# A change to a kernel

A Trainium2 kernel in Tile for eight cores. Each change is traced through the code before it is run; then its result is given, and at the end why.

## The inputs

From the reference program:

~~~python
D_MODEL = 2048
BATCH = 1
SEQ = 512
DEPTH = 1
D_MIX = D_MODEL
NSA_HEADS = 16
NSA_KV_GROUPS = 4
NSA_REP = NSA_HEADS // NSA_KV_GROUPS
HEAD_DIM = 64
NSA_WIDTH = NSA_HEADS * HEAD_DIM
GMLP_WIDTH = D_MIX - NSA_WIDTH
GMLP_GROUPS = 8
GMLP_GROUP_DIM = GMLP_WIDTH // GMLP_GROUPS
GMLP_CHUNK = 128
CMP_BLOCK = 32
CMP_STRIDE = 16
CMP_HIDDEN = 256
SEL_BLOCK = 64
SEL_TOPK = 16
WINDOW = 512
Q_BLOCK = 128
N_BRANCH = 3
Q_COLS = NSA_WIDTH
KV_COLS = NSA_KV_GROUPS * HEAD_DIM
GATE_COLS = NSA_HEADS * N_BRANCH
IN_COLS = Q_COLS + 6 * KV_COLS + GATE_COLS + 2 * GMLP_WIDTH
D_FF = 5632
CONV_WIDTH = 3
NORM_EPS = 1e-6
LN_EPS = 1e-5
NEG_BIG = -1e30
SEL_BIG = 1e9
kernel_name = "hybrid_nsa_gmlp_convffn"
_drawn_inputs = setup_float32
def setup_float32(seed: int = 0) -> dict:
    key = jax.random.key(0)
    ks = jax.random.split(key, 18)
    f32 = jnp.float32
    nrm = lambda k, shape, s: jax.random.normal(k, shape, f32) * s
    return {
        "x": nrm(ks[0], (BATCH, SEQ, D_MODEL), 1.0),
        "attn_norm_w": 1.0 + nrm(ks[1], (D_MODEL,), 0.02),
        "w_in": nrm(ks[2], (D_MODEL, IN_COLS), D_MODEL ** -0.5),
        "q_norm_w": 1.0 + nrm(ks[3], (HEAD_DIM,), 0.02),
        "k_norm_w": 1.0 + nrm(ks[4], (N_BRANCH, HEAD_DIM), 0.02),
        "cmp_pos": nrm(ks[5], (2, CMP_BLOCK, HEAD_DIM), 0.1),
        "cmp_w1": nrm(ks[6], (2, CMP_BLOCK * HEAD_DIM, CMP_HIDDEN), (CMP_BLOCK * HEAD_DIM) ** -0.5),
        "cmp_w2": nrm(ks[7], (2, CMP_HIDDEN, HEAD_DIM), CMP_HIDDEN ** -0.5),
        "gmlp_ln_w": 1.0 + nrm(ks[8], (GMLP_WIDTH,), 0.02),
        "gmlp_ln_b": nrm(ks[9], (GMLP_WIDTH,), 0.02),
        "spatial_w": nrm(ks[10], (GMLP_GROUPS, GMLP_CHUNK, GMLP_CHUNK), 0.5 * GMLP_CHUNK ** -0.5),
        "spatial_b": 1.0 + nrm(ks[11], (GMLP_GROUPS, GMLP_CHUNK), 0.1),
        "w_out": nrm(ks[12], (D_MIX, D_MODEL), D_MIX ** -0.5),
        "ffn_norm_w": 1.0 + nrm(ks[13], (D_MODEL,), 0.02),
        "w_up": nrm(ks[14], (D_MODEL, 2 * D_FF), D_MODEL ** -0.5),
        "conv_w": nrm(ks[15], (CONV_WIDTH, 2 * D_FF), CONV_WIDTH ** -0.5),
        "conv_b": nrm(ks[16], (2 * D_FF,), 0.02),
        "w_down": nrm(ks[17], (D_FF, D_MODEL), D_FF ** -0.5),
    }
def setup_float32(seed=0):
    import zlib
    import numpy as np
    out = dict(_drawn_inputs(seed))
    spreads = {}
    factors = {'attn_norm_w': 4.316,
     'q_norm_w': 8.0,
     'k_norm_w': 8.0,
     'gmlp_ln_w': 8.0,
     'gmlp_ln_b': 8.0,
     'ffn_norm_w': 4.065,
     'conv_b': 4.262}
    for name, (base, spread) in spreads.items():
        noise = np.random.default_rng([zlib.crc32(name.encode()), seed]).standard_normal(out[name].shape)
        drawn = base * np.exp(spread * noise) if base else spread * noise
        out[name] = jnp.asarray(drawn.astype(out[name].dtype))
    for name, factor in factors.items():
        out[name] = (out[name] * factor).astype(out[name].dtype)
    return out
def setup_inputs():
    return {k: jnp.asarray(v).astype(jnp.bfloat16) for k, v in setup_float32(0).items()}
~~~

## The kernel

This version passes the check below. Parts that the changes do not touch are left out, as marked.

~~~python
import numpy as np
import concourse.bass as bass
from concourse import mybir
AF = mybir.ActivationFunctionType
ALU = mybir.AluOpType
AX = mybir.AxisListType
BF = mybir.dt.bfloat16
F16 = mybir.dt.float16
F32 = mybir.dt.float32
EIGHT = ("core_a", "core_b", "hbm")
NEG = -1e30
def input_shard_spec():
    return {
        "w_out": (None, EIGHT),
        "w_down": (None, EIGHT),
        "spatial_w": (EIGHT, None, None),
        "spatial_b": (EIGHT, None),
        "gmlp_ln_w": (EIGHT,),
        "gmlp_ln_b": (EIGHT,),
        "ffn_norm_w": (EIGHT,),
    }
def _consts():
# ... lines 23 to 38 left out
    kc = np.zeros((64, 128), np.float32)
    ks[0] = 1
    kw[1] = 1
    kc[2] = 1
# ... lines 43 to 52 left out
    pair = (p[:, None] % 64 == p[None, :] % 64).astype(np.float32)
    qrows = qrows.reshape(8, 2, 2, 512).transpose(0, 2, 1, 3).reshape(16, 1024)
    return pair, par, cb, ident.astype(np.float16), ident, krows, qrows
def kernel(tc, ins, outs):
    nc = tc.nc
    V, S, G, PE, SP = nc.vector, nc.scalar, nc.gpsimd, nc.tensor, nc.sync
# ... lines 59 to 64 left out
    ):
        def T(pool, shape, dt, name, **kw):
            return pool.tile(shape, dt, name=name, **kw)
        def PA(shape, dt=F32, tag="A"):
            ctr[0] += 1
            tot = 512 if dt == F32 else 1024
            t = ps.tile([128, tot], dt, name=f"ps{ctr[0]}", tag=tag)
            v = t[:, : int(np.prod(shape[1:]))]
            if len(shape) == 3:
                v = v.rearrange("p (a b) -> p a b", a=shape[1])
            if len(shape) == 4:
                v = v.rearrange("p (a b c) -> p a b c", a=shape[1], b=shape[2])
            return v
        def W(shape, dt, name, bufs=2, pool=None):
            ctr[0] += 1
            return (pool or wk).tile(shape, dt, name=f"{name}_{ctr[0]}", tag=name, bufs=bufs)
        mix = T(per, [128, 8, 4, 256], BF, "mix")
        mixA = [mix[:, :, 0], mix[:, :, 1]]
        mixB = [mix[:, :, 2], mix[:, :, 3]]
        x1g = [T(per, [128, 8, 2, 256], BF, f"x1g{h}") for h in range(2)]
        lng = T(per, [128, 8, 8], F32, "lng")
        ssg = [T(per, [128, 8, 2], F32, f"ssg{h}") for h in range(2)]
# ... lines 87 to 95 left out
        ag2 = [ag2t[:], mix[0:64, :, 3]]
        shared = [mix] + x1g + [lng] + ssg + [ag0t] + ag1t + [ag2t]
        wo = T(per, [128, 16, 256], BF, "wo")
        wu1 = T(per, [128, 16, 768], BF, "wu1")
        cb = T(per, [128, 1408], BF, "cb")
        id16 = T(per, [128, 128], F16, "id16")
        id32 = T(per, [128, 128], F32, "id32")
        ones32 = T(per, [128, 128], F32, "ones32")
        onesb = T(per, [128, 2], BF, "onesb")
        half_neg = T(per, [128, 8], F32, "half_neg")
        vr1 = T(per, [128, 128], BF, "vr1")
        vr2 = T(per, [128, 128], BF, "vr2")
        vc1 = T(per, [128, 64], F32, "vc1")
        vc2 = T(per, [128, 64], F32, "vc2")
        identb, mask_t = cb[:, 0:128], cb[:, 128:256]
        trim, tcm, mct = cb[:, 256:768], cb[:, 768:896], cb[:, 896:1408]
        x = ins["x"]
        win = ins["w_in"].rearrange("(k p) n -> p k n", p=128)
        pid = SP.partition_id()
        grp = pid // 2
# ... lines 116 to 122 left out
        d_qr = nc.inline_tensor(c_qr)
        par = pid % 2
        vslot = (V.partition_id() // 2) * 2
        early_cm = tc.sbuf_pool(name="early", bufs=1)
        early = early_cm.__enter__()
        wi = T(early, [128, 16, 582], BF, "wi")
        w1 = T(early, [128, 16, 256], BF, "w1")
        xTs = [
            x1g[i][:].rearrange("p r t c -> p (r t c)").bitcast(F16).rearrange("p (t k) -> p t k", k=8) for i in range(2)
        ]
        xo = T(early, [128, 1024], BF, "xo")
        xoT = [T(early, [128, 64, 8], F16, f"xoT{i}") for i in range(2)]
        pair = T(early, [128, 128], F32, "pair")
        def ld(dst, src):
            SP.dma_start(out=dst, in_=src)
        def wi_load(lo, off, n):
            ld(wi[:, :, lo : lo + n], win[:, :, bass.ds(off, n)])
        for i in range(2):
            ld(xo[64 * i : 64 * i + 64, :], x[0, bass.ds(pid * 64, 64), 1024 * i : 1024 * i + 1024])
        S.dma_start(out=id16[:], in_=d_i16[:, :])
        S.dma_start(out=vr1[0:16, :], in_=ins["attn_norm_w"].rearrange("(r c) -> r c", c=128))
        S.dma_start(out=pair[:], in_=d_pair[:, :])
        V.memset(half_neg[:], -0.5)
        QA = T(wk, [128, 2, 512], F16, "QA")
        QB = T(wk, [128, 2, 512], F16, "QB")
        KS = T(wk, [128, 512], F16, "KS")
        KW = T(wk, [128, 512], F16, "KW")
        KC = T(wk, [128, 128], F16, "KC")
        w2 = T(wk, [128, 2, 64], BF, "w2")
        spw = T(wk, [128, 128], BF, "spw")
        lnb_bc = T(wk, [128, 128], BF, "lnb_bc")
        sb_bc = T(wk, [128, 128], BF, "sb_bc")
        xs = T(per, [128, 4, 256], BF, "xs")
        def gld(dst, src):
            G.dma_start(out=dst, in_=src)
        wi_load(0, grp * 64 + par * 256 + 1536, 64)
        wi_load(64, grp * 64 + par * 256 + 2048, 64)
        wi_load(128, grp * 64 + par * 256 + 1024, 64)
        gpid = G.partition_id()
        gpar = gpid % 2
        gld(vr1[16:32, :], ins["cmp_pos"].rearrange("i (c l) d -> (i c) (l d)", l=2)[bass.ds(gpar * 16, 16), :])
        for i in range(2):
            cs = slice(64 * i, 64 * i + 64)
            gld(vr1[32:33, cs], ins["q_norm_w"].rearrange("(o d) -> o d", o=1))
            gld(vr1[33:34, cs], ins["k_norm_w"][1 + i : 2 + i, :])
            gld(vr1[34:35, cs], ins["k_norm_w"][0:1, :])
        gld(vr1[35:36, :], ins["gmlp_ln_w"].rearrange("(o d) -> o d", o=1))
        gld(vr1[36:38, :], d_par[bass.ds(gpar * 2, 2), :])
        gld(vr1[38:40, :], ins["ffn_norm_w"].rearrange("(r c) -> r c", c=128))
        G.memset(QA[64:128], 0.0)
        G.memset(QB[0:64], 0.0)
        G.memset(KC[0:64, :], 0.0)
        G.memset(ones32[:], 1.0)
        G.memset(onesb[:], 1.0)
        def gate(ap):
            ld(scr[0:1, ntok[0] : ntok[0] + 1], ap if ap.dtype == BF else ap.bitcast(BF)[:, 0:1])
            ntok[0] += 1
        scr = T(per, [128, 64], BF, "scr")
        ntok = [0]
        last = []
        def bulk(dst, src):
            if len(last) >= 2:
                prev = last.pop(0)
# ... lines 186 to 223 left out
        def late_small():
            for w in range(4):
                src = ins["conv_w"][w] if w < 3 else ins["conv_b"]
                for half in range(2):
                    a = src[bass.ds(pid * 704 + 5632 * half, 640)].rearrange("(r c) -> r c", c=128)
                    ld(vr2[w * 11 + half * 5 : w * 11 + half * 5 + 5, :], a)
                    a = src[bass.ds(pid * 704 + 5632 * half + 640, 64)].rearrange("(o c) -> o c", o=1)
                    ld(vr2[w * 11 + 10 : w * 11 + 11, 64 * half : 64 * half + 64], a)
            ld(id32[:], d_i32[:, :])
# ... lines 233 to 235 left out
        cc = cc_cm.__enter__()
        sem = iter(cc.sems)
        def bcast(dst, src, pat):
            s = next(sem)
            inc = cc.remote_dma_broadcast_einops(dst, src, remote_sem=s, repeat=pat)
            return lambda: cc.wait_inc(s, inc, acquire=[dst])
        def rsqrt(dst, ss, scale, eps, n, name):
            m_ = W([128, 8], F32, "rs_" + name)
            V.tensor_scalar(m_[:, 0:n], ss, scale, eps, ALU.mult, ALU.add)
            G.tensor_tensor(dst, m_[:, 0:n], half_neg[:, 0:n], ALU.pow)
        anw = T(per, [128, 16], F32, "anw")
        pan = PA([128, 16], F32, tag="B")
        PE.matmul(pan[:, 0:16], vr1[0:16, :], id16[0:16, 0:16], start=True, stop=True)
        V.tensor_copy(anw[:], pan[:, 0:16])
        ss2 = T(early, [128, 2], F32, "ss2")
        xj = T(early, [128, 1024], BF, "xj")
        S.activation(xj[:, 0:512], xo[:, 0:512], AF.Square, accum_out=ss2[:, 0:1])
        V.tensor_tensor_reduce(
            out=xj[:, 512:1024], in0=xo[:, 512:1024], in1=xo[:, 512:1024], op0=ALU.mult, op1=ALU.add,
            scale=1.0, scalar=0.0, accum_out=ss2[:, 1:2],
        )
        ss = T(early, [128, 1], F32, "ss1")
        V.tensor_tensor(ss[:], ss2[:, 0:1], ss2[:, 1:2], ALU.add)
        psx = PA([128, 2], tag="B")
        PE.matmul(psx[:, 0:1], pair[:], ss[:], start=True, stop=True)
        xr = T(early, [128, 1], F32, "xr")
        rsqrt(xr[:], psx[:, 0:1], 1.0 / 2048, 1e-6, 1, "x")
        xd = T(early, [128, 128], F16, "xd")
        V.tensor_scalar(xd[:], id16[:], xr[:, 0:1], None, ALU.mult)
        w_x = []
        for q in range(2):
            p_ = PA([128, 4, 2, 64], tag="A")
            for j in range(4):
                k = 4 * q + j
                PE.matmul(
                    p_.rearrange("p k i t -> p k (i t)")[:, j], xo[:, k * 128 : k * 128 + 128], xd[:], start=True, stop=True
                )
            for i in range(2):
# ... lines 274 to 291 left out
        CX = T(early, [128, 512], F16, "CX")
        VT = T(wk, [128, 4, 2, 65], F16, "VT")
        V.memset(VT[:], 1.0)
        VC = T(wk, [128, 65], F16, "VC")
# ... lines 296 to 300 left out
        gat = T(wk, [128, 4, 6], F32, "gat")
# ... lines 302 to 310 left out
        kcx = T(early, [64, 96], F16, "kcx")
        V.memset(kcx[:], 0.0)
        def blk_x(b, k):
            return xTs[k // 8][:, b * 128 : b * 128 + 128, k % 8]
        def proj_x(h):
            p_ = PA([128, 2, 192])
            pxs[h] = p_
            for i in range(2):
                for k in range(16):
                    PE.matmul(p_[:, i], blk_x(2 * h + i, k), wi[:, k, 0:192], start=k == 0, stop=k == 15)
        def proj_q(h):
            p_ = PA([128, 2, 134])
            pqs[h] = p_
            for i in range(2):
                for k in range(16):
                    PE.matmul(p_[:, i], blk_x(2 * h + i, k), wi[:, k, 192:326], start=k == 0, stop=k == 15)
        def diags(r):
            out_ = []
            for i in range(4):
                t = W([128, 128], F16, "qkd", 4)
                V.tensor_scalar(t[:], id16[:], r[:, i : i + 1], None, ALU.mult)
                out_.append(t)
            return out_
        def stats(src):
            sq = W([128, 2, 128], BF, "qksq", 2, early)
            S.activation(sq[:], src, AF.Square)
            ss_ = W([128, 4], F32, "qkss")
            V.tensor_reduce(ss_[:], sq[:].rearrange("p b (a d) -> p (b a) d", d=64), AX.X, ALU.add)
            r = W([128, 4], F32, "qkr")
            rsqrt(r[:], ss_[:], 1.0 / 64, 1e-6, 4, "qk")
            return r
        def chain_x(h):
            hs = slice(h * 256, h * 256 + 256)
            p_ = pxs[h]
            r = stats(p_[:, :, 0:128])
            tx = W([128, 2, 128], F16, "tokx", 2, early)
            S.copy(tx[:], p_[:, :, 0:128])
            tcx = W([128, 2, 128], F16, "tokc", 2, early)
            for i in range(2):
                V.tensor_copy(tcx[:, :, 64 * i : 64 * i + 64], p_[:, :, 128:192])
            d = diags(r)
            pk = PA([128, 4, 128], tag="B")
            for x_ in range(2):
                for i in range(2):
                    PE.matmul(pk[:, 2 * x_ + i], tx[:, i], d[2 * i + x_][:], start=True, stop=True)
            kp = W([128, 2, 128], F32, "kp", 2, early)
            for x_ in range(2):
                rows = slice(64 * x_, 64 * x_ + 64)
                V.tensor_scalar(kp[rows], pk[rows, 2 * x_ : 2 * x_ + 2], kcol[rows, 0:1], None, ALU.mult)
            V.scalar_tensor_tensor(pay[:, 2 * h : 2 * h + 2], p_[:, :, 0:128], vc1[:, 36:37], kp[:], ALU.mult, ALU.add)
            pc = PA([128, 2, 128], tag="B")
            for i in range(2):
                PE.matmul(pc[:, i], tcx[:, i], id16[:], start=True, stop=True)
            S.copy(CX[:, hs], pc.rearrange("p b t -> p (b t)"))
# ... lines 365 to 382 left out
        def kv_in(h):
            hs = slice(h * 256, h * 256 + 256)
            V.tensor_copy(KS[0:64, hs], kvg[h][0:64, bass.ds(vslot, 1), :].rearrange("p o c -> p (o c)"))
            V.tensor_copy(KW[64:128, hs], kvg[h][64:128, bass.ds(vslot, 1), :].rearrange("p o c -> p (o c)"))
            V.tensor_copy(
                VT[:, 2 * h : 2 * h + 2, :, 0:64],
                kvg[h][:, bass.ds(vslot + 1, 1), :].rearrange("p o (b a d) -> p (o b) a d", b=2, a=2),
            )
        def gates():
            g = gat[:].rearrange("p b c -> p (b c)")
            V.tensor_scalar(g, g, 0.5, 0.5, ALU.mult, ALU.add)
        def proj_v():
            p_ = PA([128, 4, 128])
            for b in range(4):
                for k in range(16):
                    PE.matmul(p_[:, b], blk_x(b, k), wi[:, k, 326:454], start=k == 0, stop=k == 15)
                S.activation(vg[:, b], p_[:, b], AF.Gelu_apprx_tanh, accum_out=lns[:, b, 0:1])
                j_ = W([128, 512], BF, "sj", 1)[:, 0:128]
                V.tensor_tensor_reduce(
                    out=j_, in0=vg[:, b], in1=vg[:, b], op0=ALU.mult, op1=ALU.add, scale=1.0, scalar=0.0,
                    accum_out=lns[:, b, 1:2],
                )
        def proj_u():
            p_ = PA([128, 512])
            for k in range(16):
                PE.matmul(p_, wi[:, k, 454:582], xTs[k // 8][:, :, k % 8], start=k == 0, stop=k == 15)
            S.activation(uT[:], p_, AF.Gelu_apprx_tanh)
        def compress():
# ... lines 411 to 430 left out
            pk = PA([128, 64], tag="B")
            for ct in range(2):
                PE.matmul(pk, hidT[:, ct, :], w2[:, ct], start=ct == 0, stop=ct == 1)
            V.tensor_copy(kct[:, 0:64], pk)
            V.tensor_copy(kcx[0:32, 32:96], pk[0:32, :])
            j_ = W([128, 64], F32, "kcj", 1)
            ss = W([128, 1], F32, "kcss")
            S.activation(j_[:], pk, AF.Square, accum_out=ss[:])
            r = W([128, 1], F32, "kcr")
            rsqrt(r[:], ss[:], 1.0 / 64, 1e-6, 1, "kc")
            d = W([128, 128], F16, "qkd", 4)
            V.tensor_scalar(d[:], id16[:], r[:, 0:1], None, ALU.mult)
            pt = PA([128, 128], tag="B")
            PE.matmul(pt, kct[:], d[:], start=True, stop=True)
            V.tensor_scalar(kcx[0:64, 0:32], pt[0:64, 0:32], vc1[0:64, 34:35], None, ALU.mult)
        def cc_in():
            V.tensor_copy(KC[0:64, 0:32], ccg[:, bass.ds(vslot, 1), 0:32].rearrange("p o c -> p (o c)"))
            V.tensor_copy(VC[0:32, 0:64], ccg[0:32, bass.ds(vslot + 1, 1), 32:96].rearrange("p o c -> p (o c)"))
        oT = [T(wk, [128, 256], BF, f"oT{h}") for h in range(2)]
        mt = [T(wk, [128, 2, 2, 128], F16, f"mt{h}") for h in range(2)]
        for h in range(2):
            V.memset(mt[h][:], 0.0)
        mx = [T(wk, [128, 2, 2, 3], F32, f"mx{h}") for h in range(2)]
        KQ = ((KS, QA), (KW, QB))
        def att_s(h):
            for a in range(2):
                for i in range(2):
                    b = 2 * h + i
                    bs = slice(b * 128, b * 128 + 128)
                    nk = (b + 1) * 128
                    for br, (K, Q) in enumerate(KQ):
                        p_ = PA([128, 512], tag="B")
                        PE.matmul(p_[:, 0:nk], Q[:, a, bs], K[:, 0:nk], start=True, stop=True)
                        j_ = W([128, 512], BF, "sj", 1)
                        V.tensor_tensor_reduce(
                            out=j_[:, 0:nk], in0=p_[:, 0:nk], in1=trim[:, 512 - nk : 512], op0=ALU.add, op1=ALU.max,
                            scale=1.0, scalar=-3e38, accum_out=mx[h][:, a, i, br : br + 1],
                        )
        def att_sc(h):
            p_ = PA([128, 4, 32], tag="B")
            for a in range(2):
                for i in range(2):
                    b = 2 * h + i
                    bs = slice(b * 128, b * 128 + 128)
                    PE.matmul(p_[:, 2 * a + i], QA[:, a, bs], KC[:, 0:32], start=True, stop=True)
            t = W([128, 4, 32], F32, "scm", 1)
            tm = tcm[:, h * 64 : h * 64 + 64]
            for a in range(2):
                V.tensor_tensor(
                    t[:, 2 * a : 2 * a + 2].rearrange("p i n -> p (i n)"),
                    p_[:, 2 * a : 2 * a + 2].rearrange("p i n -> p (i n)"), tm, ALU.add,
                )
            V.tensor_reduce(mx[h][:, :, :, 2].rearrange("p a i -> p (a i)"), t[:], AX.X, ALU.max)
        def att_t(h):
            hs = slice(h * 256, h * 256 + 256)
            V.tensor_scalar(mt[h][:, :, :, 64:67], mx[h][:], -60000.0, -1.0, ALU.max, ALU.mult)
            V.tensor_scalar(mt[h][:, :, :, 0:3], mx[h][:], -60000.0, -1.0, ALU.max, ALU.mult)
            pm = PA([128, 4, 128], F16, tag="B")
            for a in range(2):
                for i in range(2):
                    PE.transpose(pm[:, 2 * a + i], mt[h][:, a, i], id16[:])
            V.tensor_copy(QA[64:67, :, hs], pm[64:67].rearrange("p (a i) q -> p a (i q)", a=2))
            V.tensor_copy(QB[0:3, :, hs], pm[0:3].rearrange("p (a i) q -> p a (i q)", a=2))
        PT = {}
        def att_e(h):
# ... lines 496 to 521 left out
            for a in range(2):
                PE.matmul(p_[:, a], KC[:], QA[:, a, hs], start=True, stop=False)
                PE.matmul(p_[:, a], identb, mct[:, hs], start=False, stop=True)
            pt = W([128, 2, 256], F16, "PTc", 1)
            S.activation(pt[:], p_, AF.Exp)
            PT[h, 2] = pt
        def att_o(h):
            for i in range(2):
                b = 2 * h + i
                po = PA([128, 6, 65], tag="B")
                for a in range(2):
                    PE.matmul(po[:, 3 * a], PT[h, 2][:, a, i * 128 : i * 128 + 128], VC[:], start=True, stop=True)
                    for br in range(2):
                        for j in range(b + 1):
                            if j < 2 * h + 1:
                                l = PT[h, a, br][:, j, i * 128 : i * 128 + 128]
                            else:
                                l = PT[h, a, br][:, j, 0:128]
                            PE.matmul(po[:, 3 * a + 1 + br], l, VT[:, j, br], start=j == 0, stop=j == b)
                cf = W([128, 6], F32, "cf")
                V.tensor_scalar(cf[:], po[:, :, 64], 1e-30, None, ALU.max)
                V.reciprocal(cf[:], cf[:])
                V.tensor_tensor(cf[:], cf[:], gat[:, b], ALU.mult)
                o1 = W([128, 6, 64], F16, "o1", 1)
                V.tensor_tensor(o1[:], po[:, :, 0:64], cf[:].unsqueeze(2).broadcast_to((128, 6, 64)), ALU.mult)
                o2 = W([128, 2, 64], F16, "o2")
                ov = o1[:].rearrange("p (a r) d -> p a r d", a=2)
                V.tensor_tensor(o2[:], ov[:, :, 0], ov[:, :, 1], ALU.add)
                V.tensor_tensor(o2[:], o2[:], ov[:, :, 2], ALU.add)
                pT = PA([128, 128], F16, tag="B")
                PE.transpose(pT, o2[:].rearrange("p a d -> p (a d)"), id16[:])
                S.copy(oT[h][:, i * 128 : i * 128 + 128], pT)
        wT = T(wk, [128, 128], F16, "wT")
        GC = T(wk, [128, 128], F32, "GC")
        def gmlp_setup():
            sm = W([128, 128], F16, "spm", 1)
            G.affine_select(sm[:], spw[:], pattern=[[-1, 128]], base=0, channel_multiplier=1, compare_op=ALU.is_ge, fill=0.0)
            p_ = PA([128, 128], F16, tag="B")
            PE.transpose(p_, sm[:], id16[:])
            V.tensor_copy(wT[:], p_)
            p2 = PA([128, 128], tag="B")
            PE.matmul(p2, lnb_bc[:], wT[:], start=True, stop=True)
            V.tensor_tensor(GC[:], p2, sb_bc[:], ALU.add)
        bT = [T(wk, [128, 256], BF, f"bT{h}") for h in range(2)]
        def gmlp():
            st = W([128, 8], F32, "lst")
            V.tensor_reduce(st[:], lng[:].rearrange("p r c -> p c r"), AX.X, ALU.add)
            s3 = st[:].rearrange("p (b s) -> p b s", s=2)
            mu = W([128, 4], F32, "mu")
            V.tensor_scalar(mu[:], s3[:, :, 0], 1.0 / 1024, None, ALU.mult)
            mu2 = W([128, 4], F32, "mu2")
            V.tensor_tensor(mu2[:], mu[:], mu[:], ALU.mult)
            var = W([128, 4], F32, "var")
            V.scalar_tensor_tensor(var[:], s3[:, :, 1], 1.0 / 1024, mu2[:], ALU.mult, ALU.subtract)
            r = W([128, 4], F32, "lr")
            rsqrt(r[:], var[:], 1.0, 1e-5, 4, "ln")
            p_ = PA([128, 4, 128], tag="B")
            for b in range(4):
                vh = W([128, 128], F16, "vh")
                V.tensor_scalar(vh[:], vg[:, b], mu[:, b : b + 1], r[:, b : b + 1], ALU.subtract, ALU.mult)
                PE.matmul(p_[:, b], vh[:], wT[:], start=True, stop=True)
            t = W([128, 4, 128], F16, "gt", 1)
            V.scalar_tensor_tensor(
                t[:], p_, vc1[:, 35:36], GC[:].unsqueeze(1).broadcast_to((128, 4, 128)), ALU.mult, ALU.add
            )
            for h in range(2):
                V.tensor_tensor(
                    bT[h][:], t[:, 2 * h : 2 * h + 2].rearrange("p a b -> p (a b)"), uT[:, 256 * h : 256 * h + 256], ALU.mult
                )
        x1r = [T(per, [128, 2, 256], BF, f"x1r{h}") for h in range(2)]
        x1w = [T(wk, [128, 2, 256], BF, f"x1w{h}") for h in range(2)]
        sst = [T(wk, [128, 2], F32, f"sst{h}") for h in range(2)]
        def wout(h):
            p_ = PA([128, 2, 256])
            for ct in range(2):
                cs = slice(ct * 128, ct * 128 + 128)
                for R in range(8):
                    PE.matmul(p_[:, ct], wo[:, 8 + R, cs], mixB[h][:, R], start=R == 0, stop=False)
                for i in range(2):
                    PE.matmul(p_[:, ct, i * 128 : i * 128 + 128], xs[:, 2 * h + i, cs], identb, start=False, stop=False)
                for R in range(8):
                    PE.matmul(p_[:, ct], wo[:, R, cs], mixA[h][:, R], start=False, stop=R == 7)
                V.tensor_scalar(x1w[h][:, ct], p_[:, ct], vc1[:, 38 + ct : 39 + ct], None, ALU.mult)
            sq = W([128, 2, 256], BF, "x1sq", 1)
            S.activation(sq[:], p_, AF.Square)
            S.copy(x1r[h][:], p_)
            p2 = PA([128, 2], tag="B")
            for i in range(2):
                for ct in range(2):
                    PE.matmul(p2[:, i : i + 1], sq[:, ct, i * 128 : i * 128 + 128], onesb[:, 0:1], start=ct == 0, stop=ct == 1)
            V.tensor_copy(sst[h][:], p2)
        R2 = [T(per, [128, 256], F32, f"R2{h}") for h in range(2)]
        def r2(h):
            s = W([128, 2], F32, "r2s")
            V.tensor_reduce(s[:], ssg[h][:].rearrange("p r c -> p c r"), AX.X, ALU.add)
            r = W([128, 2], F32, "r2r")
            rsqrt(r[:], s[:], 1.0 / 2048, 1e-6, 2, "r2")
            p_ = PA([128, 256], tag="B")
            for i in range(2):
                d = W([128, 128], F32, "r2d")
                V.tensor_scalar(d[:], id32[:], r[:, i : i + 1], None, ALU.mult)
                PE.matmul(p_[:, i * 128 : i * 128 + 128], ones32[:], d[:], start=True, stop=True)
            V.tensor_copy(R2[h][:], p_)
        qw8_t = T(per, [128, 1], F32, "qw8")
        kcol = T(per, [128, 1], F32, "kcol")
        pv = PA([128, 64], F32, tag="B")
        PE.matmul(pv[:, 0:40], vr1[0:40, :], id16[0:40, 0:40], start=True, stop=True)
        V.tensor_copy(vc1[:, 0:40], pv[:, 0:40])
        V.tensor_scalar(qw8_t[:], vc1[:, 32:33], 0.125, None, ALU.mult)
        V.tensor_tensor(kcol[:], vc1[:, 33:34], vc1[:, 37:38], ALU.mult)
        proj_x(0)
        proj_x(1)
        chain_x(0)
        w_k0 = bcast(kvg[0], pay[:, 0:2].rearrange("p b c -> p (b c)"), "R p c -> S p R c")
        proj_q(0)
        chain_x(1)
        w_k1 = bcast(kvg[1], pay[:, 2:4].rearrange("p b c -> p (b c)"), "R p c -> S p R c")
        w_k0()
        w_k1()
        chain_q(0)
        compress()
        w_cc = bcast(ccg, kcx[:], "R p c -> S p R c")
        w_cc()
        proj_q(1)
        chain_q(1)
        kv_in(0)
        att_s(0)
        proj_v()
        w_ln = bcast(lng[:], lns[:].rearrange("p b s -> p (b s)"), "R p c -> S p R c")
        w_ln()
        kv_in(1)
        att_s(1)
        gates()
        cc_in()
        att_sc(0)
        att_t(0)
        att_e(0)
        proj_u()
        gmlp_setup()
        early_cm.__exit__(None, None, None)
        late_cm = tc.sbuf_pool(name="late", bufs=1)
        late = late_cm.__enter__()
# ... lines 664 to 683 left out
                in_=wdr.rearrange("(m t) x n -> t x m n", t=2)[half, 640:704],
            )
        V.memset(tail[:], 0.0)
        att_sc(1)
        att_o(0)
        w_a0 = bcast(mixA[0], oT[0][:], "R p c -> S p R c")
        w_a0()
        att_t(1)
        att_e(1)
        gmlp()
        w_b0 = bcast(mixB[0], bT[0][:], "R p c -> S p R c")
        w_b0()
        w_b1 = bcast(mixB[1], bT[1][:], "R p c -> S p R c")
        w_b1()
        att_o(1)
        w_a1 = bcast(mixA[1], oT[1][:], "R p c -> S p R c")
        w_a1()
        wout(0)
        w_x0 = bcast(x1g[0][:], x1w[0][:], "R p t c -> S p R t c")
        w_s0 = bcast(ssg[0][:], sst[0][:], "R p c -> S p R c")
        w_x0()
        w_s0()
        wout(1)
        w_x1 = bcast(x1g[1][:], x1w[1][:], "R p t c -> S p R t c")
        w_s1 = bcast(ssg[1][:], sst[1][:], "R p c -> S p R c")
        w_x1()
        w_s1()
        r2(0)
        pv2 = PA([128, 64], F32, tag="B")
        PE.matmul(pv2[:, 0:44], vr2[0:44, :], id16[0:44, 0:44], start=True, stop=True)
        V.tensor_copy(vc2[:, 0:44], pv2[:, 0:44])
        def up_cols(j):
            if j < 3:
                return [(wu1, j * 128, 128), (wu1, 384 + j * 128, 128)]
            if j < 5:
                return [(wu2, (j - 3) * 128, 128), (wu2, 256 + (j - 3) * 128, 128)]
            return [(wu2, 512, 128)]
        def up(h, j):
            cols = up_cols(j)
            n = len(cols)
            p_ = PA([128, n, 256])
            for i, (w, c, m_) in enumerate(cols):
                for k in range(16):
                    PE.matmul(p_[:, i], w[:, k, c : c + 128], x1g[h][:, k // 2, k % 2], start=k == 0, stop=k == 15)
            tl = [j, 5 + j] if n == 2 else [10]
            cv = []
            for i, ti in enumerate(tl):
                hb = W([128, 258], BF, "hb", 4, late)
                G.tensor_copy(hb[:, 0:2], tail[:, ti])
                V.tensor_tensor(hb[:, 2:258], p_[:, i], R2[h][:], ALU.mult)
                if h == 0:
                    G.tensor_copy(tail[:, ti], hb[:, 256:258])
                c = W([128, 256], BF, "cv", 4)
                V.tensor_scalar(c[:], hb[:, 0:256], vc2[:, ti : ti + 1], vc2[:, 33 + ti : 34 + ti], ALU.mult, ALU.add)
                V.scalar_tensor_tensor(c[:], hb[:, 1:257], vc2[:, 11 + ti : 12 + ti], c[:], ALU.mult, ALU.add)
                V.scalar_tensor_tensor(c[:], hb[:, 2:258], vc2[:, 22 + ti : 23 + ti], c[:], ALU.mult, ALU.add)
                cv.append(c)
            sg = W([128, 256], BF, "sg", 3, late)
            if n == 2:
                S.activation(sg[:], cv[0][:], AF.Silu)
                V.tensor_tensor(actp[h][:, j], sg[:], cv[1][:], ALU.mult)
            else:
                S.activation(sg[0:64], cv[0][0:64], AF.Silu)
                V.tensor_tensor(actp[h][0:64, j], sg[0:64], cv[0][64:128], ALU.mult)
        def ffn_up(h):
            waits = []
            for j in range(6):
                up(h, j)
                if j == 2:
                    waits.append(bcast(ag0[h], actp[h][:, 0:3], "R p t c -> S p R t c"))
                if j == 4:
                    waits.append(bcast(ag1[h], actp[h][:, 3:5], "R p t c -> S p R t c"))
                if j == 5:
                    waits.append(bcast(ag2[h], actp[h][0:64, 5], "R p c -> S p R c"))
            for w in waits:
                w()
        def down(h):
            a2 = ag2[h].rearrange("p (m t) c -> p m t c", t=2)
            V.tensor_copy(mg[h][0:64], a2[:, :, 0])
            V.tensor_copy(mg[h][64:128], a2[:, :, 1])
            for i in range(2):
                b = 2 * h + i
                bs = slice(i * 128, i * 128 + 128)
                p_ = PA([128, 256])
                first = True
                for R in range(8):
                    for j in range(3):
                        PE.matmul(p_, ag0[h][:, R, j, bs], wd[:, R * 5 + j], start=first, stop=False)
                        first = False
                for R in range(8):
                    for j in range(2):
                        PE.matmul(p_, ag1[h][:, R, j, bs], wd[:, R * 5 + 3 + j], start=False, stop=False)
                for ct in range(2):
                    PE.matmul(p_[:, ct * 128 : ct * 128 + 128], x1r[h][:, ct, bs], identb, start=False, stop=False)
                for m_ in range(4):
                    PE.matmul(p_, mg[h][:, m_, bs], wd5[:, m_], start=False, stop=m_ == 3)
                op = W([128, 256], BF, "outp", 2)
                V.tensor_copy(op[:], p_)
                dst = x1g[h][:].rearrange("p (i r) t c -> p i r (t c)", i=2)[:, i].rearrange("p r (t c) -> p (r t) c", t=2)
                w = bcast(dst, op[:], "R p c -> S p R c")
                w()
                SP.dma_start(
                    out=out[0, b * 128 : b * 128 + 128, :].rearrange("p (r c) -> p r c", r=8), in_=dst
                )
        ffn_up(0)
        r2(1)
        ffn_up(1)
        down(0)
        down(1)
        cc_cm.__exit__(None, None, None)
        late_cm.__exit__(None, None, None)
~~~

## The check

Each version is built for the chip and then run in the instruction-level simulator with its race detector on. The run must end, and the outputs must be finite and agree with the reference within bounds. A version can fail by a data race, a semaphore race, a deadlock, NaN or inf, wrong values, a read of memory that it has not written, or a refusal by the build. The simulator fills memory that was never written with NaN and refuses most reads of bytes that still belong to an earlier tile. Tile gives a tile its slot at its first write; tiles of one tag take their slots in the order in which the code first writes them, while other ready work may be reordered; a deadlock over slots is found when the kernel is built.

## Change 1, to the kernel above

~~~diff
--- before.py
+++ after.py
@@ -102,7 +102,6 @@
         id32 = T(per, [128, 128], F32, "id32")
         ones32 = T(per, [128, 128], F32, "ones32")
         onesb = T(per, [128, 2], BF, "onesb")
-        half_neg = T(per, [128, 8], F32, "half_neg")
         vr1 = T(per, [128, 128], BF, "vr1")
         vr2 = T(per, [128, 128], BF, "vr2")
         vc1 = T(per, [128, 64], F32, "vc1")
@@ -123,6 +122,16 @@
         d_qr = nc.inline_tensor(c_qr)
         par = pid % 2
         vslot = (V.partition_id() // 2) * 2
+        QA = T(wk, [128, 2, 512], F16, "QA")
+        QB = T(wk, [128, 2, 512], F16, "QB")
+        KS = T(wk, [128, 512], F16, "KS")
+        KW = T(wk, [128, 512], F16, "KW")
+        KC = T(wk, [128, 128], F16, "KC")
+        w2 = T(wk, [128, 2, 64], BF, "w2")
+        spw = T(wk, [128, 128], BF, "spw")
+        lnb_bc = T(wk, [128, 128], BF, "lnb_bc")
+        sb_bc = T(wk, [128, 128], BF, "sb_bc")
+        xs = T(per, [128, 4, 256], BF, "xs")
         early_cm = tc.sbuf_pool(name="early", bufs=1)
         early = early_cm.__enter__()
         wi = T(early, [128, 16, 582], BF, "wi")
@@ -133,6 +142,7 @@
         xo = T(early, [128, 1024], BF, "xo")
         xoT = [T(early, [128, 64, 8], F16, f"xoT{i}") for i in range(2)]
         pair = T(early, [128, 128], F32, "pair")
+        wz = T(early, [128, 256], BF, "wz")
         def ld(dst, src):
             SP.dma_start(out=dst, in_=src)
         def wi_load(lo, off, n):
@@ -142,17 +152,12 @@
         S.dma_start(out=id16[:], in_=d_i16[:, :])
         S.dma_start(out=vr1[0:16, :], in_=ins["attn_norm_w"].rearrange("(r c) -> r c", c=128))
         S.dma_start(out=pair[:], in_=d_pair[:, :])
-        V.memset(half_neg[:], -0.5)
-        QA = T(wk, [128, 2, 512], F16, "QA")
-        QB = T(wk, [128, 2, 512], F16, "QB")
-        KS = T(wk, [128, 512], F16, "KS")
-        KW = T(wk, [128, 512], F16, "KW")
-        KC = T(wk, [128, 128], F16, "KC")
-        w2 = T(wk, [128, 2, 64], BF, "w2")
-        spw = T(wk, [128, 128], BF, "spw")
-        lnb_bc = T(wk, [128, 128], BF, "lnb_bc")
-        sb_bc = T(wk, [128, 128], BF, "sb_bc")
-        xs = T(per, [128, 4, 256], BF, "xs")
+        V.memset(wz[:], 0.0)
+        V.memset(QA[64:128], 0.0)
+        V.memset(QB[0:64], 0.0)
+        V.memset(KC[0:64, :], 0.0)
+        V.memset(ones32[:], 1.0)
+        V.memset(onesb[:], 1.0)
         def gld(dst, src):
             G.dma_start(out=dst, in_=src)
         wi_load(0, grp * 64 + par * 256 + 1536, 64)
@@ -166,14 +171,9 @@
             gld(vr1[32:33, cs], ins["q_norm_w"].rearrange("(o d) -> o d", o=1))
             gld(vr1[33:34, cs], ins["k_norm_w"][1 + i : 2 + i, :])
             gld(vr1[34:35, cs], ins["k_norm_w"][0:1, :])
-        gld(vr1[35:36, :], ins["gmlp_ln_w"].rearrange("(o d) -> o d", o=1))
+        S.dma_start(out=vr1[35:36, :], in_=ins["gmlp_ln_w"].rearrange("(o d) -> o d", o=1))
         gld(vr1[36:38, :], d_par[bass.ds(gpar * 2, 2), :])
-        gld(vr1[38:40, :], ins["ffn_norm_w"].rearrange("(r c) -> r c", c=128))
-        G.memset(QA[64:128], 0.0)
-        G.memset(QB[0:64], 0.0)
-        G.memset(KC[0:64, :], 0.0)
-        G.memset(ones32[:], 1.0)
-        G.memset(onesb[:], 1.0)
+        S.dma_start(out=vr1[38:40, :], in_=ins["ffn_norm_w"].rearrange("(r c) -> r c", c=128))
         def gate(ap):
             ld(scr[0:1, ntok[0] : ntok[0] + 1], ap if ap.dtype == BF else ap.bitcast(BF)[:, 0:1])
             ntok[0] += 1
@@ -239,14 +239,17 @@
             s = next(sem)
             inc = cc.remote_dma_broadcast_einops(dst, src, remote_sem=s, repeat=pat)
             return lambda: cc.wait_inc(s, inc, acquire=[dst])
-        def rsqrt(dst, ss, scale, eps, n, name):
-            m_ = W([128, 8], F32, "rs_" + name)
-            V.tensor_scalar(m_[:, 0:n], ss, scale, eps, ALU.mult, ALU.add)
-            G.tensor_tensor(dst, m_[:, 0:n], half_neg[:, 0:n], ALU.pow)
+        def rsqrt(dst, ss, eps):
+            G.tensor_scalar(dst, ss, eps, -0.5, ALU.add, ALU.pow)
         anw = T(per, [128, 16], F32, "anw")
+        def warm(n):
+            p_ = PA([128, 512], tag="A")
+            for _ in range(n):
+                PE.matmul(p_[:, 0:256], wz[:, 0:128], wz[:], start=True, stop=True)
+        warm(10)
         pan = PA([128, 16], F32, tag="B")
         PE.matmul(pan[:, 0:16], vr1[0:16, :], id16[0:16, 0:16], start=True, stop=True)
-        V.tensor_copy(anw[:], pan[:, 0:16])
+        V.tensor_scalar(anw[:], pan[:, 0:16], 2048.0**0.5, None, ALU.mult)
         ss2 = T(early, [128, 2], F32, "ss2")
         xj = T(early, [128, 1024], BF, "xj")
         S.activation(xj[:, 0:512], xo[:, 0:512], AF.Square, accum_out=ss2[:, 0:1])
@@ -256,10 +259,14 @@
         )
         ss = T(early, [128, 1], F32, "ss1")
         V.tensor_tensor(ss[:], ss2[:, 0:1], ss2[:, 1:2], ALU.add)
+        warm(8)
         psx = PA([128, 2], tag="B")
         PE.matmul(psx[:, 0:1], pair[:], ss[:], start=True, stop=True)
+        warm(8)
         xr = T(early, [128, 1], F32, "xr")
-        rsqrt(xr[:], psx[:, 0:1], 1.0 / 2048, 1e-6, 1, "x")
+        xr0 = T(early, [128, 1], F32, "xr0")
+        V.tensor_copy(xr0[:], psx[:, 0:1])
+        rsqrt(xr[:], xr0[:], 2048e-6)
         xd = T(early, [128, 128], F16, "xd")
         V.tensor_scalar(xd[:], id16[:], xr[:, 0:1], None, ALU.mult)
         w_x = []
@@ -337,7 +344,7 @@
             ss_ = W([128, 4], F32, "qkss")
             V.tensor_reduce(ss_[:], sq[:].rearrange("p b (a d) -> p (b a) d", d=64), AX.X, ALU.add)
             r = W([128, 4], F32, "qkr")
-            rsqrt(r[:], ss_[:], 1.0 / 64, 1e-6, 4, "qk")
+            rsqrt(r[:], ss_[:], 64e-6)
             return r
         def chain_x(h):
             hs = slice(h * 256, h * 256 + 256)
@@ -397,7 +404,7 @@
                 for k in range(16):
                     PE.matmul(p_[:, b], blk_x(b, k), wi[:, k, 326:454], start=k == 0, stop=k == 15)
                 S.activation(vg[:, b], p_[:, b], AF.Gelu_apprx_tanh, accum_out=lns[:, b, 0:1])
-                j_ = W([128, 512], BF, "sj", 1)[:, 0:128]
+                j_ = W([128, 512], BF, "sj", 3)[:, 0:128]
                 V.tensor_tensor_reduce(
                     out=j_, in0=vg[:, b], in1=vg[:, b], op0=ALU.mult, op1=ALU.add, scale=1.0, scalar=0.0,
                     accum_out=lns[:, b, 1:2],
@@ -437,12 +444,12 @@
             ss = W([128, 1], F32, "kcss")
             S.activation(j_[:], pk, AF.Square, accum_out=ss[:])
             r = W([128, 1], F32, "kcr")
-            rsqrt(r[:], ss[:], 1.0 / 64, 1e-6, 1, "kc")
+            rsqrt(r[:], ss[:], 64e-6)
             d = W([128, 128], F16, "qkd", 4)
             V.tensor_scalar(d[:], id16[:], r[:, 0:1], None, ALU.mult)
             pt = PA([128, 128], tag="B")
             PE.matmul(pt, kct[:], d[:], start=True, stop=True)
-            V.tensor_scalar(kcx[0:64, 0:32], pt[0:64, 0:32], vc1[0:64, 34:35], None, ALU.mult)
+            V.tensor_scalar(kcx[0:64, 0:32], pt[0:64, 0:32], vc1[0:64, 34:35], 8.0, ALU.mult, ALU.mult)
         def cc_in():
             V.tensor_copy(KC[0:64, 0:32], ccg[:, bass.ds(vslot, 1), 0:32].rearrange("p o c -> p (o c)"))
             V.tensor_copy(VC[0:32, 0:64], ccg[0:32, bass.ds(vslot + 1, 1), 32:96].rearrange("p o c -> p (o c)"))
@@ -461,7 +468,7 @@
                     for br, (K, Q) in enumerate(KQ):
                         p_ = PA([128, 512], tag="B")
                         PE.matmul(p_[:, 0:nk], Q[:, a, bs], K[:, 0:nk], start=True, stop=True)
-                        j_ = W([128, 512], BF, "sj", 1)
+                        j_ = W([128, 512], BF, "sj", 3)
                         V.tensor_tensor_reduce(
                             out=j_[:, 0:nk], in0=p_[:, 0:nk], in1=trim[:, 512 - nk : 512], op0=ALU.add, op1=ALU.max,
                             scale=1.0, scalar=-3e38, accum_out=mx[h][:, a, i, br : br + 1],
@@ -526,11 +533,12 @@
             S.activation(pt[:], p_, AF.Exp)
             PT[h, 2] = pt
         def att_o(h):
+            pos = []
             for i in range(2):
                 b = 2 * h + i
                 po = PA([128, 6, 65], tag="B")
+                pos.append(po)
                 for a in range(2):
-                    PE.matmul(po[:, 3 * a], PT[h, 2][:, a, i * 128 : i * 128 + 128], VC[:], start=True, stop=True)
                     for br in range(2):
                         for j in range(b + 1):
                             if j < 2 * h + 1:
@@ -538,19 +546,31 @@
                             else:
                                 l = PT[h, a, br][:, j, 0:128]
                             PE.matmul(po[:, 3 * a + 1 + br], l, VT[:, j, br], start=j == 0, stop=j == b)
-                cf = W([128, 6], F32, "cf")
-                V.tensor_scalar(cf[:], po[:, :, 64], 1e-30, None, ALU.max)
-                V.reciprocal(cf[:], cf[:])
-                V.tensor_tensor(cf[:], cf[:], gat[:, b], ALU.mult)
-                o1 = W([128, 6, 64], F16, "o1", 1)
-                V.tensor_tensor(o1[:], po[:, :, 0:64], cf[:].unsqueeze(2).broadcast_to((128, 6, 64)), ALU.mult)
-                o2 = W([128, 2, 64], F16, "o2")
-                ov = o1[:].rearrange("p (a r) d -> p a r d", a=2)
-                V.tensor_tensor(o2[:], ov[:, :, 0], ov[:, :, 1], ALU.add)
-                V.tensor_tensor(o2[:], o2[:], ov[:, :, 2], ALU.add)
-                pT = PA([128, 128], F16, tag="B")
-                PE.transpose(pT, o2[:].rearrange("p a d -> p (a d)"), id16[:])
-                S.copy(oT[h][:, i * 128 : i * 128 + 128], pT)
+                for a in range(2):
+                    PE.matmul(po[:, 3 * a], PT[h, 2][:, a, i * 128 : i * 128 + 128], VC[:], start=True, stop=True)
+            cfs = [W([128, 6], F32, "cf") for _ in range(2)]
+            o1s = [W([128, 6, 64], F16, "o1", 2) for _ in range(2)]
+            o2s = [W([128, 2, 64], F16, "o2") for _ in range(2)]
+            for i in range(2):
+                V.tensor_scalar(cfs[i][:], pos[i][:, :, 64], 1e-30, None, ALU.max)
+            for i in range(2):
+                V.reciprocal(cfs[i][:], cfs[i][:])
+            for i in range(2):
+                V.tensor_tensor(cfs[i][:], cfs[i][:], gat[:, 2 * h + i], ALU.mult)
+            for i in range(2):
+                V.tensor_tensor(
+                    o1s[i][:], pos[i][:, :, 0:64], cfs[i][:].unsqueeze(2).broadcast_to((128, 6, 64)), ALU.mult
+                )
+            for i in range(2):
+                ov = o1s[i][:].rearrange("p (a r) d -> p a r d", a=2)
+                V.tensor_tensor(o2s[i][:], ov[:, :, 0], ov[:, :, 1], ALU.add)
+            for i in range(2):
+                ov = o1s[i][:].rearrange("p (a r) d -> p a r d", a=2)
+                V.tensor_tensor(o2s[i][:], o2s[i][:], ov[:, :, 2], ALU.add)
+            pT = PA([128, 2, 128], F16, tag="B")
+            for i in range(2):
+                PE.transpose(pT[:, i], o2s[i][:].rearrange("p a d -> p (a d)"), id16[:])
+            S.copy(oT[h][:], pT.rearrange("p i t -> p (i t)"))
         wT = T(wk, [128, 128], F16, "wT")
         GC = T(wk, [128, 128], F32, "GC")
         def gmlp_setup():
@@ -563,18 +583,22 @@
             PE.matmul(p2, lnb_bc[:], wT[:], start=True, stop=True)
             V.tensor_tensor(GC[:], p2, sb_bc[:], ALU.add)
         bT = [T(wk, [128, 256], BF, f"bT{h}") for h in range(2)]
-        def gmlp():
+        lnm = {}
+        def gmlp_stats():
             st = W([128, 8], F32, "lst")
             V.tensor_reduce(st[:], lng[:].rearrange("p r c -> p c r"), AX.X, ALU.add)
             s3 = st[:].rearrange("p (b s) -> p b s", s=2)
-            mu = W([128, 4], F32, "mu")
+            mu = T(wk, [128, 4], F32, "mu")
             V.tensor_scalar(mu[:], s3[:, :, 0], 1.0 / 1024, None, ALU.mult)
             mu2 = W([128, 4], F32, "mu2")
             V.tensor_tensor(mu2[:], mu[:], mu[:], ALU.mult)
             var = W([128, 4], F32, "var")
             V.scalar_tensor_tensor(var[:], s3[:, :, 1], 1.0 / 1024, mu2[:], ALU.mult, ALU.subtract)
-            r = W([128, 4], F32, "lr")
-            rsqrt(r[:], var[:], 1.0, 1e-5, 4, "ln")
+            r = T(wk, [128, 4], F32, "lr")
+            rsqrt(r[:], var[:], 1e-5)
+            lnm["mu"], lnm["r"] = mu, r
+        def gmlp():
+            mu, r = lnm["mu"], lnm["r"]
             p_ = PA([128, 4, 128], tag="B")
             for b in range(4):
                 vh = W([128, 128], F16, "vh")
@@ -591,20 +615,24 @@
         x1r = [T(per, [128, 2, 256], BF, f"x1r{h}") for h in range(2)]
         x1w = [T(wk, [128, 2, 256], BF, f"x1w{h}") for h in range(2)]
         sst = [T(wk, [128, 2], F32, f"sst{h}") for h in range(2)]
+        sqx = {}
         def wout(h):
-            p_ = PA([128, 2, 256])
+            sq = W([128, 2, 256], BF, "x1sq", 2)
+            sqx[h] = sq
             for ct in range(2):
+                p_ = PA([128, 256])
                 cs = slice(ct * 128, ct * 128 + 128)
                 for R in range(8):
-                    PE.matmul(p_[:, ct], wo[:, 8 + R, cs], mixB[h][:, R], start=R == 0, stop=False)
+                    PE.matmul(p_, wo[:, 8 + R, cs], mixB[h][:, R], start=R == 0, stop=False)
                 for i in range(2):
-                    PE.matmul(p_[:, ct, i * 128 : i * 128 + 128], xs[:, 2 * h + i, cs], identb, start=False, stop=False)
+                    PE.matmul(p_[:, i * 128 : i * 128 + 128], xs[:, 2 * h + i, cs], identb, start=False, stop=False)
                 for R in range(8):
-                    PE.matmul(p_[:, ct], wo[:, R, cs], mixA[h][:, R], start=False, stop=R == 7)
-                V.tensor_scalar(x1w[h][:, ct], p_[:, ct], vc1[:, 38 + ct : 39 + ct], None, ALU.mult)
-            sq = W([128, 2, 256], BF, "x1sq", 1)
-            S.activation(sq[:], p_, AF.Square)
-            S.copy(x1r[h][:], p_)
+                    PE.matmul(p_, wo[:, R, cs], mixA[h][:, R], start=False, stop=R == 7)
+                V.tensor_scalar(x1w[h][:, ct], p_, vc1[:, 38 + ct : 39 + ct], None, ALU.mult)
+                S.activation(sq[:, ct], p_, AF.Square)
+                S.copy(x1r[h][:, ct], p_)
+        def x1ss(h):
+            sq = sqx[h]
             p2 = PA([128, 2], tag="B")
             for i in range(2):
                 for ct in range(2):
@@ -615,11 +643,11 @@
             s = W([128, 2], F32, "r2s")
             V.tensor_reduce(s[:], ssg[h][:].rearrange("p r c -> p c r"), AX.X, ALU.add)
             r = W([128, 2], F32, "r2r")
-            rsqrt(r[:], s[:], 1.0 / 2048, 1e-6, 2, "r2")
+            rsqrt(r[:], s[:], 2048e-6)
             p_ = PA([128, 256], tag="B")
             for i in range(2):
                 d = W([128, 128], F32, "r2d")
-                V.tensor_scalar(d[:], id32[:], r[:, i : i + 1], None, ALU.mult)
+                V.tensor_scalar(d[:], id32[:], r[:, i : i + 1], 2048.0**0.5, ALU.mult, ALU.mult)
                 PE.matmul(p_[:, i * 128 : i * 128 + 128], ones32[:], d[:], start=True, stop=True)
             V.tensor_copy(R2[h][:], p_)
         qw8_t = T(per, [128, 1], F32, "qw8")
@@ -627,8 +655,9 @@
         pv = PA([128, 64], F32, tag="B")
         PE.matmul(pv[:, 0:40], vr1[0:40, :], id16[0:40, 0:40], start=True, stop=True)
         V.tensor_copy(vc1[:, 0:40], pv[:, 0:40])
-        V.tensor_scalar(qw8_t[:], vc1[:, 32:33], 0.125, None, ALU.mult)
-        V.tensor_tensor(kcol[:], vc1[:, 33:34], vc1[:, 37:38], ALU.mult)
+        V.tensor_copy(qw8_t[:], vc1[:, 32:33])
+        V.scalar_tensor_tensor(kcol[:], vc1[:, 33:34], 8.0, vc1[:, 37:38], ALU.mult, ALU.mult)
+        warm(24)
         proj_x(0)
         proj_x(1)
         chain_x(0)
@@ -645,18 +674,20 @@
         proj_q(1)
         chain_q(1)
         kv_in(0)
+        cc_in()
+        att_sc(0)
+        att_sc(1)
         att_s(0)
         proj_v()
         w_ln = bcast(lng[:], lns[:].rearrange("p b s -> p (b s)"), "R p c -> S p R c")
         w_ln()
+        gmlp_stats()
+        att_t(0)
         kv_in(1)
         att_s(1)
-        gates()
-        cc_in()
-        att_sc(0)
-        att_t(0)
         att_e(0)
         proj_u()
+        gates()
         gmlp_setup()
         early_cm.__exit__(None, None, None)
         late_cm = tc.sbuf_pool(name="late", bufs=1)
@@ -684,15 +715,14 @@
                 in_=wdr.rearrange("(m t) x n -> t x m n", t=2)[half, 640:704],
             )
         V.memset(tail[:], 0.0)
-        att_sc(1)
+        gmlp()
+        att_t(1)
         att_o(0)
+        w_b0 = bcast(mixB[0], bT[0][:], "R p c -> S p R c")
+        w_b0()
         w_a0 = bcast(mixA[0], oT[0][:], "R p c -> S p R c")
         w_a0()
-        att_t(1)
         att_e(1)
-        gmlp()
-        w_b0 = bcast(mixB[0], bT[0][:], "R p c -> S p R c")
-        w_b0()
         w_b1 = bcast(mixB[1], bT[1][:], "R p c -> S p R c")
         w_b1()
         att_o(1)
@@ -700,31 +730,34 @@
         w_a1()
         wout(0)
         w_x0 = bcast(x1g[0][:], x1w[0][:], "R p t c -> S p R t c")
+        w_x0()
+        wout(1)
+        x1ss(0)
         w_s0 = bcast(ssg[0][:], sst[0][:], "R p c -> S p R c")
-        w_x0()
         w_s0()
-        wout(1)
         w_x1 = bcast(x1g[1][:], x1w[1][:], "R p t c -> S p R t c")
-        w_s1 = bcast(ssg[1][:], sst[1][:], "R p c -> S p R c")
         w_x1()
-        w_s1()
-        r2(0)
         pv2 = PA([128, 64], F32, tag="B")
         PE.matmul(pv2[:, 0:44], vr2[0:44, :], id16[0:44, 0:44], start=True, stop=True)
         V.tensor_copy(vc2[:, 0:44], pv2[:, 0:44])
+        ups = {}
         def up_cols(j):
             if j < 3:
                 return [(wu1, j * 128, 128), (wu1, 384 + j * 128, 128)]
             if j < 5:
                 return [(wu2, (j - 3) * 128, 128), (wu2, 256 + (j - 3) * 128, 128)]
             return [(wu2, 512, 128)]
-        def up(h, j):
+        def up_mm(h, j):
             cols = up_cols(j)
             n = len(cols)
             p_ = PA([128, n, 256])
+            ups[h, j] = p_
             for i, (w, c, m_) in enumerate(cols):
                 for k in range(16):
                     PE.matmul(p_[:, i], w[:, k, c : c + 128], x1g[h][:, k // 2, k % 2], start=k == 0, stop=k == 15)
+        def up_post(h, j):
+            n = 2 if j < 5 else 1
+            p_ = ups[h, j]
             tl = [j, 5 + j] if n == 2 else [10]
             cv = []
             for i, ti in enumerate(tl):
@@ -748,14 +781,22 @@
         def ffn_up(h):
             waits = []
             for j in range(6):
-                up(h, j)
+                up_mm(h, j)
+                if h == 0 and j == 0:
+                    r2(0)
+                    x1ss(1)
+                    waits.append(bcast(ssg[1][:], sst[1][:], "R p c -> S p R c"))
+                    waits[-1]()
+                if h == 0 and j == 3:
+                    r2(1)
+                up_post(h, j)
                 if j == 2:
                     waits.append(bcast(ag0[h], actp[h][:, 0:3], "R p t c -> S p R t c"))
                 if j == 4:
                     waits.append(bcast(ag1[h], actp[h][:, 3:5], "R p t c -> S p R t c"))
                 if j == 5:
                     waits.append(bcast(ag2[h], actp[h][0:64, 5], "R p c -> S p R c"))
-            for w in waits:
+            for w in waits[-3:]:
                 w()
         def down(h):
             a2 = ag2[h].rearrange("p (m t) c -> p m t c", t=2)
@@ -786,7 +827,6 @@
                     out=out[0, b * 128 : b * 128 + 128, :].rearrange("p (r c) -> p r c", r=8), in_=dst
                 )
         ffn_up(0)
-        r2(1)
         ffn_up(1)
         down(0)
         down(1)
~~~

### Trace

1. Hunks in order.
- `half_neg` is removed. QA to sb_bc (pool wk) and xs (pool per) are declared earlier. `wz` is added in `early`, 512 B per partition.
- The memsets of QA[64:128], QB[0:64], KC[0:64], ones32 and onesb move from G to V, and wz gets one. The loads of vr1[35:36] and vr1[38:40] move to S.
- `rsqrt` becomes one G.tensor_scalar (add, pow) on an unscaled sum. `warm` adds dummy matmuls in tag A. anw is scaled by sqrt(2048), and xr0 copies psx.
- Stats use 64e-6. Tag `sj` goes from 1 to 3 slots. kcx gains a factor of 8.
- `att_o`: two `po` tiles together, the compressed matmul last, `o1` with 2 slots, one joint pT.
- `gmlp` splits into stats and body. `wout` takes one bank per ct, `x1sq` goes to 2 slots, and `x1ss` is split off.
- r2 gains sqrt(2048). qw8_t loses 0.125 and kcol gains 8.
- cc_in, att_sc, att_t, gates, gmlp and the broadcasts b0, x0, s0, s1 are reordered. `up` splits into `up_mm` and `up_post`. `waits[-3:]`.

2. Scaling. New r = (sum + n·eps)^-0.5 = old r / sqrt(n).
- For x, n = 2048: xr is about 0.022, a normal F16 value, and anw carries 45.25. The lines that apply anw are left out.
- For q, r carries 1/8, which was qw8_t's 0.125. chain_q is left out, but the product balances if it uses r and qw8_t as named.
- For k, `pk` carries 1/8 and kcol carries 8. For the compressed key, `vc1[0:64, 34:35], 8.0, ALU.mult, ALU.mult` restores 8, and the value half `kcx[0:32, 32:96]` never met r.
- R2 gets `r` times `2048.0**0.5`. For gmlp the scale was 1.0. A zero row gives at most (64e-6)^-0.5 = 125 in F16. All balance.

3. Is any G operand in PSUM? The PSUM page of the Trainium skill bars GpSimd from PSUM. psx is a PSUM tile, and `V.tensor_copy(xr0[:], psx[:, 0:1])` moves it to SBUF first. The others (`ss_`, kcss, var, r2s) are SBUF tiles. Pow already ran on G as a tensor_tensor; the Trainium skill does not say more on pow in a tensor_scalar, and no printed line rejects it.

4. Early writes. V.memset of QA, QB and KC precedes every printed write to them, and the left-out loads follow in program order. `wz` is written before `warm(10)` reads wz[:, 0:128] and wz[:]. The warm output is 256 fp32 columns, 1 KiB of a bank. Each matmul has start=True and stop=True, and nothing reads it, so its slot is released after PE alone. The S loads of rows 35 and 38 to 39 are disjoint from the G rows; the pv matmul over vr1[0:40] depends on all of them.

5. Score order. QA rows 64:67 must still be zero in att_s and att_sc. For h=0: att_sc(0), att_s(0), then att_t(0). For h=1: att_sc(1), att_s(1), then att_t(1) after gmlp. att_t(h) writes only columns hs, so att_t(0) before att_s(1) touches columns 0:256 while att_s(1) reads 256:512. mx[h] slot 2 is written by att_sc and slots 0 and 1 by att_s, all before att_t(h). kv_in(0) covers K columns 0:256, enough for nk = 128 and 256; kv_in(1) precedes nk = 384 and 512. cc_in follows w_cc() and precedes att_sc. chain_q(1) precedes att_sc(1).

6. att_o slots. For h=0, po0 and po1 take tag B, then cf 0 and 1, o1 0 and 1, o2 0 and 1, then pT. Could pT wait for a po that waits for pT? The last reader of each po is the o1 multiply, which needs only cf and gat. So even two B slots come free before the transposes. For h=1 the slots reopen after h=0's adds and transposes. First writes follow i = 0, 1 in order. No cycle.

7. PSUM groups. In po the chains run one after another in one bank: (a, br) for j = 0..b, then two single matmuls with start=True. A start clears bits over the bank, yet no group is open then, and data in other columns stays. In wout, R == 0 covers all 256 columns, then the identity adds with start=False, then stop. The two ct now lie in separate tiles. V and S both read p_, and Tile orders engines by bank. pT holds 256 two-byte columns with even unit-step runs, which the PSUM page says land at their own addresses.

8. gmlp and gates. gmlp_stats follows w_ln(). mu and lr are plain wk tiles, so they survive until gmlp. gmlp follows proj_u (uT), gmlp_setup (wT, GC) and proj_v (vg). gates precedes att_o(0), whose read of gat[:, b] therefore sees the affine result.

9. Could a remote x1g[0] write hit xTs while it is still read, since xTs is a bitcast of x1g? A peer's wout(0) needs this core's mixB[0] and mixA[0]. bT comes from uT and vg, so proj_u and proj_v are done. oT[0] reads gat after `gates()`, which covers all of gat and so follows chain_q(1) and proj_q(1). Sending b0 before a0 leaves both required.

10. Are kvg and ccg views of shared tiles? Those lines are left out. kv_in(1) followed the lns broadcast before as well, and cc_in now comes sooner, so the reorder widens no such window in the printed code.

11. FFN. x1sq holds sq0 and sq1 together (wout(1) before x1ss(0)), with two slots. up_mm(0,0) keeps an A bank while r2(0) and x1ss(1) use B. Neither needs up_post(0,0), so there is no cycle. The ssg[1] wait follows its own send on every core, and r2(1) at j = 3 follows that wait. For h=0, waits holds s1, ag0, ag1, ag2; the last three are awaited at the end and s1 already was. For h=1 all three are.

12. Do peers' later writes reach live data? ag2[1] lies on mix[0:64, :, 3]; a peer sends it only after x1g[1] from this core, which follows wout(1)'s reads. Output broadcasts into x1g[0] need this core's ag2[0], after up_mm(0,5). The bcast count is unchanged, one semaphore each.

13. Space: sj adds 2048 B, x1sq 1024, o1 768 and wz 512, less the rs_ tags and half_neg. The total cannot be formed from the printed lines.

14. Weighing. No step ends in a fault. The riskiest new access is the delayed sq[1] and ssg[1] path, closed by `x1sq` with 2 slots and by `waits[-1]()` before r2(1). What remains open is the space total and the left-out chain_q and anw uses. The forecast is a pass.

Verdict before the run: it passes the check (chance of passing: 86 in 100).

### Result

The version was refused by the build.

~~~text
AssertionError: tensor_scalar on nc.gpsimd: op0=add and op1=pow must each be one of bypass, add, subtract, mult, max, min, is_equal, is_gt, is_ge, is_le, is_lt, the Pool engine's TENSOR_SCALAR op set (neuron-cc: NCC_IXCG966 "Instruction engine check failed (Pool)"; a bit-vector op pair is a Vector-engine-only form there, NCC_IBIR766). not_equal and the bit-vector ops run on nc.vector.tensor_scalar; divide, pow, mod and abs_max on neither engine's tensor_scalar
~~~

## Trying a fix

The message refuses a `tensor_scalar` on `nc.gpsimd` with op0=add and op1=pow: pow is outside the Pool engine's TENSOR_SCALAR set, and neither engine's `tensor_scalar` takes it. The only printed line with that pair is the new body of `rsqrt`, `G.tensor_scalar(dst, ss, eps, -0.5, ALU.add, ALU.pow)`. Its first printed call, for `xr`, comes before those for `ss_`, kcss, var and r2s, which share the line. Step 3 let it through. The former `G.tensor_tensor` with pow built, but it needs an exponent tensor, and the change removed `half_neg`. A repair that returns to that form has to supply that tensor and do the addition of eps separately, without a mean scale, since the callers already carry the square roots. Mending `rsqrt` serves every caller. No other printed `tensor_scalar` uses pow, and moving this one to V is refused too.

~~~diff
--- before.py
+++ after.py
@@ -103,4 +103,5 @@
         ones32 = T(per, [128, 128], F32, "ones32")
         onesb = T(per, [128, 2], BF, "onesb")
+        half_neg = T(per, [128, 8], F32, "half_neg")
         vr1 = T(per, [128, 128], BF, "vr1")
         vr2 = T(per, [128, 128], BF, "vr2")
@@ -154,4 +155,5 @@
         S.dma_start(out=pair[:], in_=d_pair[:, :])
         V.memset(wz[:], 0.0)
+        V.memset(half_neg[:], -0.5)
         V.memset(QA[64:128], 0.0)
         V.memset(QB[0:64], 0.0)
@@ -241,5 +243,8 @@
             return lambda: cc.wait_inc(s, inc, acquire=[dst])
         def rsqrt(dst, ss, eps):
-            G.tensor_scalar(dst, ss, eps, -0.5, ALU.add, ALU.pow)
+            n = dst.shape[1]
+            m_ = W([128, 8], F32, "rsm")
+            V.tensor_scalar(m_[:, 0:n], ss, eps, None, ALU.add)
+            G.tensor_tensor(dst, m_[:, 0:n], half_neg[:, 0:n], ALU.pow)
         anw = T(per, [128, 16], F32, "anw")
         def warm(n):
~~~

Pow is again a Pool `tensor_tensor`, the form that built before, and the addition is a plain V form. `n` is 1, 4 or 2, within the 8 columns of `half_neg`, which is written early. The two `rsm` slots free after each pow, so no cycle arises. They and `half_neg` take 96 bytes per partition, less than the former tags took. The space total, the left-out uses of `r` and the reordered sends were never reached by the build, so they remain the risk. Chance of passing: 77 in 100.

The patched version passed the check.

The run confirms that the version builds and passes the simulator's check once `pow` is a Pool `tensor_tensor` again; it was not run on a chip. The patch cures the fault. It gives up the single-instruction `rsqrt` on Pool and brings back `half_neg` and a scratch tile. The copy into `xr0` could now go, since V may read psx itself. The added `n`, `rsm` and memset lines were not tested apart.

## Why change 1 failed

The deciding rule is the build's own: the set of ALU ops that an engine accepts belongs to the instruction form, so both ops of a `tensor_scalar` are tested against that form's set while the kernel is built. The message faults the two ops alone and names no operand shape, dtype or memory. Before the change these lines were protected by the split in `rsqrt`: V did the multiply and add, and Pool took the power with its exponent in a tile.

On a chip. The build refuses this version, so no program exists and nothing reaches a chip.

The trace in hindsight. Step 3 went wrong. It asked whether G would read PSUM, then closed on "Pow already ran on G as a tensor_tensor" and "no printed line rejects it". That took an op legal in one instruction form as good enough for another on the same engine. The printed code held a warning: the passing `rsqrt` spent a V instruction, a scratch tile and a constant tile to give the power a tensor exponent. Step 14 then named the sq[1] and ssg[1] path as the riskiest access and left this one out; the patched version keeps that path and passes.

Step 5 says att_sc(0) comes before att_s(0), which holds, but its "For h=1: att_sc(1), att_s(1)" leaves out that att_sc(1) now precedes att_s(0) as well; the conclusion is unaffected.

To carry over. When a change moves an ALU op such as pow from `tensor_tensor` to `tensor_scalar`, check that op against the allowed set of the new instruction form on that engine; use in another form on the same engine does not show it legal.
